# Conditioned transformer block: attention, pooling branch, gated merge and seven-product feed-forward

A Trainium2 kernel in Tile, and a series of changes to it. Each change is traced through the code, then its result is given.

The front half is a Python list `stream` of items with a load, a prep and a go. One loop traces loads and preps ahead of the goes, within the limits of `raw_free` and `ahead`. Each fp32 operand of `products` is split by ScalarE and VectorE into a high and a low FP32r part, and `products` adds three matmuls of those parts into a PSUM tile. Most front-half tiles share the tag `slot` with 65 slots, attention steps run as generators advanced by `tick`, and the conditioning columns are side items spread between the main groups. After `front.close()` the feed-forward layers, apart from the groups of `first_units`, use seven block products per 2 x 2 block multiplication. Dependencies between the traced instructions are tracked on the tiles and turned into semaphore waits.

## The inputs

The reference program's inputs, by name, type and shape:

~~~text
x: float32 [1, 512, 2048]
c: float32 [1, 2048]
w_ada: float32 [1, 2048, 12288]
b_ada: float32 [1, 12288]
norm1_w: float32 [1, 2048]
w_in: float32 [1, 2048, 8192]
q_norm_w: float32 [1, 128]
k_norm_w: float32 [1, 128]
w_pool: float32 [1, 4, 256, 256]
pool_scale: float32 [1, 1024]
w_a_up: float32 [1, 1024, 2048]
w_b_up: float32 [1, 1024, 2048]
w_o: float32 [1, 2048, 2048]
norm2_w: float32 [1, 2048]
w_ff1: float32 [1, 2048, 8192]
w_ff2: float32 [1, 8192, 2048]
~~~

## The kernel

This version passes the check below. Parts that the changes do not touch are left out, as marked.

~~~python
import math
from collections import deque
from contextlib import ExitStack
import concourse.bass as bass
import concourse.tile as tile
from concourse import mybir
from concourse.masks import make_identity
from concourse._compat import with_exitstack
F32 = mybir.dt.float32
F32R = mybir.dt.float32r
AF = mybir.ActivationFunctionType
ALU = mybir.AluOpType
PSUM = bass.MemoryType.PSUM
P = 128
T = 512
D = 2048
KT = D // P
NT = T // P
NH = 8
HD = 128
EPS = 1e-6
WINDOWS = (2, 4, 8, 16)
Q0, K0, V0, GA0, GB0 = 1024, 2048, 3072, 4096, 6144
SLOTS = 65
RAW = 4
RX, SMALL = 8, 12
SPLIT = 5
AHEAD = 4
TAIL = 4
BLOCKS = (1, 1, 2, 2, 2, 2, 2, 2, 2)
EARLY = (0, 1, 1) + (0,) * 6
ON_PE = ((16, 16),) * 3 + ((12, 12),) + ((8, 12),) * 5
PLACES = (None,) + ((4, 6, 7, 2),) * 2 + ((4, 7, 10, 0),) * 6
STAGGER = 9
KEYS = 3
SECOND_V = 1
LATE = (9, 10), (11,), (12, 13, 14, 15)
def f(ap):
    return ap.bitcast(F32)
class Item:
    def __init__(self, go, load=None, prep=None, takes=None, frees=None, ticks=0, makes=None, uses=None):
        self.go, self.load, self.prep, self.takes, self.frees, self.ticks = go, load, prep, takes, frees, ticks
        one = int(go is not None and prep is not None)
        self.makes, self.uses = one if makes is None else makes, one if uses is None else uses
def loads_first(items, n):
    out = []
    for it in items:
        if it.load and len(out) < n:
            out.append(Item(None, it.load, takes=it.takes))
            it.load = it.takes = None
    return out
def spread(main, side, upto=1.0):
    out, n = [], max(1, int(len(main) * upto))
    done = 0
    for i, m in enumerate(main):
        out.append(m)
        want = min(len(side), -(-len(side) * (i + 1) // n))
        out += side[done:want]
        done = want
    return out + side[done:]
def pin_order(tc):
    last = {}
    for ins in list(tc.nc.cur_bb.bb.instructions):
        if type(ins).__name__.startswith("Bass"):
            continue
        if ins.engine in last:
            tc.add_manual_dep(ins, last[ins.engine].name,
# ... lines 68 to 71 left out
def block_kernel(ctx: ExitStack, tc: tile.TileContext, x, c, w_ada, b_ada, norm1_w, w_in, q_norm_w,
# ... lines 73 to 77 left out
    const = ctx.enter_context(tc.tile_pool(name="const", bufs=1))
    dram = ctx.enter_context(tc.tile_pool(name="dram", bufs=1, space=bass.MemoryType.DRAM))
    front = ctx.enter_context(ExitStack())
    fconst = front.enter_context(tc.tile_pool(name="fconst", bufs=1))
    wp = front.enter_context(tc.tile_pool(name="wp", bufs=RAW))
    sl = front.enter_context(tc.tile_pool(name="sl", bufs=SLOTS))
    acc = front.enter_context(tc.tile_pool(name="acc", bufs=4, space=PSUM))
    misc = front.enter_context(tc.tile_pool(name="misc", bufs=1, space=PSUM))
    count = [0]
    def name_of(name):
        count[0] += 1
        return f"{name}_{count[0]}"
    def slot(dtype=F32, name="t"):
        return sl.tile([P, T], dtype, tag="slot", name=name_of(name))
    turn = [0]
    def accum():
        turn[0] += 1
        more = phase["banks"]
        if turn[0] % (4 + more) < 4:
            return acc.tile([P, T], F32, tag="acc", name=name_of("ps"))
        return ps_pool().tile([P, T], F32, tag=phase["tag"], name=name_of("ps"))
    def misc_ps():
        return misc.tile([P, T], F32, tag="misc", name=name_of("pm"))
    def split_into(src, hi, lo, scale=None):
        if scale is None:
            nc.scalar.activation(hi, src, AF.Copy)
            nc.vector.tensor_tensor(lo, src, f(hi), op=ALU.subtract)
        else:
            nc.scalar.activation(hi, src, AF.Copy, scale=scale)
            nc.vector.scalar_tensor_tensor(lo, src, scale, f(hi), op0=ALU.mult, op1=ALU.subtract)
    def split(src, name="s", scale=None):
        hi, lo = slot(F32R, name + "h"), slot(F32R, name + "l")
        split_into(src, hi, lo, scale)
        return hi, lo
# ... lines 112 to 118 left out
    ident = const.tile([P, P], F32, name="ident")
    make_identity(nc, ident)
    ones = fconst.tile([P, P], F32, name="ones")
    nc.gpsimd.memset(ones, 1.0)
    ones_r = fconst.tile([P, P], F32R, name="ones_r")
    nc.vector.tensor_copy(ones_r, ones)
    tri_f = fconst.tile([P, P], F32, name="tri_f")
    nc.gpsimd.affine_select(out=tri_f, in_=ones, pattern=[[-1, P]], compare_op=ALU.is_gt, fill=0.0,
                            base=0, channel_multiplier=1)
    tri = fconst.tile([P, P], F32R, name="tri")
    nc.vector.tensor_copy(tri, tri_f)
    low = fconst.tile([P, P], F32R, name="low")
    nc.vector.tensor_tensor(low, ones, tri_f, op=ALU.subtract)
    rcount = fconst.tile([P, 16], F32, name="rcount")
# ... lines 133 to 135 left out
    def open_pools(sb=None, ps=None, banks=0, tag="more"):
        phase["banks"], phase["tag"], turn[0] = banks, tag, 0
        for kind, args in (("sb", sb), ("ps", ps)):
            if phase[kind] is not None:
                phase[kind][0].close()
                phase[kind] = None
            if args is not None:
                name, bufs = args
                stack = ExitStack()
                kw = {} if kind == "sb" else {"space": PSUM}
                phase[kind] = (stack, stack.enter_context(tc.tile_pool(name=name, bufs=bufs, **kw)))
    def sb_pool():
        return phase["sb"][1]
    def ps_pool():
        return phase["ps"][1]
    open_pools(("rx", RX), ("st", 3), 1, "st")
    def start_ps():
        return ps_pool().tile([P, T], F32, tag="st", name=name_of("st"))
# ... lines 154 to 167 left out
    vaT = fconst.tile([P, P], F32, name="vaT")
    cT = fconst.tile([P, 16], F32, name="cT")
    vbT = fconst.tile([P, 10], F32, name="vbT")
    baT, n1T, n2T = vaT[:, 0:96], vaT[:, 96:112], vaT[:, 112:128]
    psT = vbT[:, 2:10]
    sc = fconst.tile([P, KT], F32, name="sc")
    scz = fconst.tile([P, KT, 32], F32, name="scz")
    nc.gpsimd.memset(scz, 0.0)
    wqk = fconst.tile([P, 1], F32, name="wqk")
    def log_exp():
        nc.scalar.preload_act_table_set("natural_log_exp_and_others")
    def condition():
        pv = misc_ps()
        nc.tensor.transpose(pv[:, 0:16], vc[0:16, :], ident[0:16, 0:16])
        nc.vector.tensor_copy(cT, pv[:, 0:16])
        nc.scalar.activation(sc, cT, AF.Sigmoid)
        log_exp()
        nc.vector.tensor_tensor(sc, sc, cT, op=ALU.mult)
        nc.vector.tensor_copy(scz[:, :, 0:1], sc.rearrange("p (k o) -> p k o", o=1))
    def vectors():
        pv = misc_ps()
        nc.tensor.transpose(pv[:, 0:P], va, ident)
        nc.vector.tensor_copy(vaT, pv[:, 0:P])
        pv = misc_ps()
        nc.tensor.transpose(pv[:, 0:10], vb[0:10, :], ident[0:10, 0:10])
        nc.vector.tensor_copy(vbT, pv[:, 0:10])
        nc.vector.scalar_tensor_tensor(wqk, vbT[:, 0:1], 1.0 / math.sqrt(HD), vbT[:, 1:2],
                                       op0=ALU.mult, op1=ALU.mult)
    a1, sh1, a2, sh2, g2 = (const.tile([P, KT], F32, name=n) for n in ("a1", "sh1", "a2", "sh2", "g2"))
    def rms_rows(ssq, name):
        rv, rr, rt = (const.tile([P, NT], F32, name=name + n) for n in "vrt")
        nc.vector.tensor_reduce(rv, ssq, axis=mybir.AxisListType.X, op=ALU.add)
        nc.vector.tensor_scalar(rv, rv, 1.0 / D, EPS, op0=ALU.mult, op1=ALU.add)
        yield
        rsqrt_table(rv, rr)
        yield
        newton(rv, rr, rt)
        yield
        pr = misc_ps()
        for t in range(NT):
            nc.tensor.matmul(pr[:, t * P:(t + 1) * P], lhsT=rr[:, t:t + 1].broadcast_to([P, P]), rhs=ident,
                             start=True, stop=True)
        yield pr
        rb = slot(name="rb")
        nc.vector.tensor_copy(rb, pr)
        yield rb
# ... lines 214 to 218 left out
    def load_raw(cell, w, k0, nk, c0, width):
# ... lines 220 to 223 left out
        else:
            pool = wp if cell["pool"] == "wp" else sb_pool()
            raw = cell["raw"] = pool.tile([P, 2 * T], F32, tag="raw", name=name_of("raw"))
# ... lines 227 to 232 left out
    def split_tiles():
        return (wp.tile([P, T], F32R, tag="whi", name=name_of("whi"), bufs=SPLIT),
                wp.tile([P, T], F32R, tag="wlo", name=name_of("wlo"), bufs=SPLIT))
    def products(ps, lh, ll, rh, rl, start, stop, **kw):
        nc.tensor.matmul(ps, lhsT=lh, rhs=rh, start=start, stop=False, **kw)
        nc.tensor.matmul(ps, lhsT=lh, rhs=rl, start=False, stop=False, **kw)
        nc.tensor.matmul(ps, lhsT=ll, rhs=rh, start=False, stop=stop, **kw)
    def group(w, c0, act, evac, k_lo, k_hi, w_k0=0, token_major=False, ticks=1, tail=1):
        cells = {}
        ps, items = [None] * 4, []
        for k0 in range(k_lo, k_hi, 2):
            nk = min(2, k_hi - k0)
            cell = {"small": nk == 1}
            def load(k0=k0, nk=nk, cell=cell):
                load_raw(cell, w, w_k0 + k0, nk, c0, T)
            for kk in range(nk):
                def prep(kk=kk, cell=cell):
                    cell[kk] = split_tiles()
                    split_into(cell["raw"][:, kk * T:(kk + 1) * T], *cell[kk])
                def go(k=k0 + kk, kk=kk, cell=cell):
                    cells[k] = cell[kk]
                    if k_hi - tail <= k < k_hi - 1:
                        return
                    last = k == k_hi - 1
                    for i in range(4):
                        if ps[i] is None:
                            ps[i] = accum()
                        cols = slice(i * P, (i + 1) * P)
                        for q in range(k_hi - tail, k_hi) if last else (k,):
                            (wh, wl), (ah, al) = cells[q], act[q]
                            if token_major:
                                products(ps[i], ah[:, cols], al[:, cols], wh, wl, q == k_lo, q == k_hi - 1)
                            else:
                                products(ps[i], wh[:, cols], wl[:, cols], ah, al, q == k_lo, q == k_hi - 1)
                        if last:
                            evac(i, ps[i])
                uses = tail if k0 + kk == k_hi - 1 else 1 if k0 + kk < k_hi - tail else 0
                items.append(Item(go, load if kk == 0 else None, prep, cell if kk == 0 else None,
                                  cell if kk == nk - 1 else None, ticks, uses=uses))
        return items
    def block_group(w, c0, act, evac, k0, nk, token_major):
        cell = {"small": nk == 1}
        def load():
            load_raw(cell, w, k0, nk, c0, T)
        def prep():
# ... lines 278 to 280 left out
        def go(i):
            ps, cols = accum(), slice(i * P, (i + 1) * P)
            for kk in range(nk):
                (wh, wl), (ah, al) = cell[kk], act[k0 + kk]
                if token_major:
                    products(ps, ah[:, cols], al[:, cols], wh, wl, kk == 0, kk == nk - 1)
                else:
                    products(ps, wh[:, cols], wl[:, cols], ah, al, kk == 0, kk == nk - 1)
            evac(i, ps)
        return ([Item(lambda: go(0), load, prep, cell, cell, makes=nk, uses=0)]
                + [Item(lambda i=i: go(i)) for i in (1, 2)] + [Item(lambda: go(3), uses=nk)])
    def do(fn, *args):
        return Item(lambda: fn(*args))
    def ada(section, k0, nk, finish, on_pe=0, extra=None):
        width = nk * P
        col0 = section * D + k0 * P
        per = (T if on_pe else 2 * T) // width
        st, items = {}, []
        for c0 in range(0, KT, per):
            cell = {"small": on_pe > 0}
            def load(c0=c0, cell=cell):
                load_raw(cell, w_ada, c0, per, col0, width)
            def go(c0=c0, cell=cell):
                if c0 == 0 and on_pe:
                    st["ps"] = start_ps()
                for k in range(c0, c0 + per):
                    raw = cell["raw"][:, (k - c0) * width:(k - c0 + 1) * width]
                    if k < on_pe:
                        j = k % 4
                        nc.tensor.matmul(st["ps"][32 * j:32 * (j + 1), 0:width], lhsT=scz[:, k, :], rhs=raw,
                                         start=k < 4, stop=k >= on_pe - 4, tile_position=(0, 32 * j),
                                         skip_group_check=True)
                        continue
                    if k == on_pe:
                        st["sum"] = slot(name="ada")
                    s = st["sum"][:, 0:width]
                    if k == 0:
                        nc.vector.tensor_scalar(s, raw, sc[:, 0:1], None, op0=ALU.mult)
                    else:
                        before = st["ps"][:, 0:width] if k == on_pe else s
                        nc.vector.scalar_tensor_tensor(s, raw, sc[:, k:k + 1], before, op0=ALU.mult, op1=ALU.add)
            if on_pe:
                items.append(Item(go, load, takes=cell, frees=cell))
            else:
                items.append(Item(None, load, go, takes=cell, frees=cell))
        if on_pe:
            def copy():
                if on_pe == KT:
                    st["sum"] = slot(name="ada")
                    nc.scalar.activation(st["sum"][:, 0:width], st["ps"][:, 0:width], AF.Copy)
            return items, [Item(copy)] + [Item(lambda fn=fn: fn(st)) for fn in finish]
        return items + [Item(None, extra if n == 0 else None, lambda fn=fn: fn(st))
                        for n, fn in enumerate(finish)]
    def ada_columns(section, k0, nk, dest, norm=None, on_pe=0):
        def finish(st):
            s, pr = st["sum"], misc_ps()
            for j in range(nk):
                nc.tensor.matmul(pr[:, j:j + 1], lhsT=s[:, j * P:(j + 1) * P], rhs=ones[:, 0:1],
                                 start=True, stop=True)
            bias = baT[:, section * KT + k0:section * KT + k0 + nk]
            o = dest[:, k0:k0 + nk]
            if norm is None:
                nc.vector.tensor_tensor(o, pr[:, 0:nk], bias, op=ALU.add)
            else:
                nc.vector.scalar_tensor_tensor(o, pr[:, 0:nk], 1.0, bias, op0=ALU.add, op1=ALU.add)
                nc.vector.tensor_tensor(o, o, norm[:, k0:k0 + nk], op=ALU.mult)
        return ada(section, k0, nk, ([] if on_pe else [lambda st: None]) + [finish], on_pe)
    def ada_rows(section, kb, dest):
        col0, cell = section * D + kb * T, {}
        def load():
            cell["b"] = slot(name="brow")
            nc.sync.dma_start(cell["b"][0:1, :], b_ada[col0:col0 + T].rearrange("(o n) -> o n", o=1))
        def parts(st):
            s = st["sum"]
            nc.vector.tensor_tensor(s[0:1, :], s[0:1, :], cell["b"][0:1, :], op=ALU.add)
            st["hi"], st["lo"] = split(s, "adr")
        def sums(st):
            pr = st["pr"] = misc_ps()
            nc.tensor.matmul(pr, lhsT=ones_r, rhs=st["hi"], start=True, stop=False)
            nc.tensor.matmul(pr, lhsT=ones_r, rhs=st["lo"], start=False, stop=True)
            dest[kb] = slot(name="gate")
            nc.scalar.activation(dest[kb], pr, AF.Copy)
        return ada(section, 4 * kb, 4, [parts, lambda st: None, lambda st: None, sums], extra=load)
    side, waiting = [], deque()
    clock = {"now": 0, "next": 0}
    def tick():
        clock["now"] += 1
        if waiting and clock["now"] >= clock["next"] and waiting[0][0]():
            _, makers, gap = waiting.popleft()
            side.extend(m() for m in makers)
            clock["next"] = clock["now"] + gap
        for g in list(side):
            try:
                next(g)
            except StopIteration:
                side.remove(g)
    def drain():
        while side or waiting:
            tick()
    def each(fn, args):
        def steps():
            for a in args:
                fn(a)
                yield
        return steps()
    h = [None] * KT
    xT = [slot(name="xT") for _ in range(KT)]
    ssq = const.tile([P, NT, 4], F32, name="ssq")
    condition()
    norm = rms_rows(ssq, "n1")
    for half in range(2):
        ts = (2 * half, 2 * half + 1)
        cols = slice(half * 256, half * 256 + 256)
        for t in ts:
            for j in range(4):
                nc.scalar.activation(slot(name="junk"), xs[t][j], AF.Square, accum_out=ssq[:, t, j:j + 1])
        for k in range(0, KT, 2):
            if half and 4 <= k <= 8:
                next(norm)
            pt = start_ps()
            for kk in range(2):
                for i, t in enumerate(ts):
                    o, kc = kk * 256 + i * P, (k + kk) % 4 * P
                    nc.tensor.transpose(pt[:, o:o + P], xs[t][k // 4][:, kc:kc + P], ident)
            nc.vector.tensor_copy(xT[k][:, cols], pt[:, 0:256])
            if half:
                nc.scalar.activation(xT[k + 1][:, cols], pt[:, 256:512], AF.Copy)
            else:
                nc.vector.tensor_copy(xT[k + 1][:, cols], pt[:, 256:512])
    rb = {}
    rb[1] = list(norm)[-1]
    vectors()
    def make_h(k, apart=False):
        hh, hl = slot(F32R, "hh"), slot(F32R, "hl")
        nc.vector.scalar_tensor_tensor(xT[k], xT[k], a1[:, k:k + 1], rb[1], op0=ALU.mult, op1=ALU.mult)
        if apart:
            yield
        nc.scalar.activation(hh, xT[k], AF.Identity, bias=sh1[:, k:k + 1])
        yield
        nc.vector.scalar_tensor_tensor(hl, xT[k], sh1[:, k:k + 1], f(hh), op0=ALU.add, op1=ALU.subtract)
        h[k] = (hh, hl)
        yield
    first = {n: [None] * 4 for n in ("qk0", "v0", "qk1", "v1")}
    plan = ((("qk0"), (Q0, K0), False), ("v0", V0, True), ("qk1", (Q0 + 256, K0 + 256), False),
            ("v1", V0 + 512, True))
    def add_up(tiles, b):
        def evac(i, ps):
            if b == 0:
                tiles[i] = slot(name="sum")
                nc.scalar.activation(tiles[i], ps, AF.Copy)
            else:
                nc.vector.tensor_tensor(tiles[i], ps, tiles[i], op=ALU.add)
        return evac
    raw_free.update(rx=RX, sl=SMALL)
    stream = []
    starts = [sum(BLOCKS[:b]) for b in range(len(BLOCKS))]
    def ada_block(b, main):
        k0, nk = starts[b], BLOCKS[b]
        g1, (copy1, end1) = ada_columns(1, k0, nk, a1, n1T, on_pe=ON_PE[b][0])
        g0, (copy0, end0) = ada_columns(0, k0, nk, sh1, on_pe=ON_PE[b][1])
        steps = [make_h(k, not main) for k in range(k0, k0 + nk)]
        hs = [do(next, g) for _ in range(2 if main else 3) for g in steps]
        if not main:
            return g1 + [copy1] + g0 + [end1, copy0] + hs[:1] + [end0] + hs[1:]
        n1, e1, e0, early = PLACES[b] if main else (0, 0, 0, 0)
        return (loads_first(main, 4 if EARLY[b] else 0) + spread(main[:n1], g1) + [copy1] + spread(main[n1:e1], g0)
                + [end1, copy0] + main[e1:e0] + [end0] + hs[:early] + spread(main[e0:], hs[early:], 0.6))
    stream += ada_block(0, [])
    lead = len(stream)
    for b, (k0, nk) in enumerate(zip(starts, BLOCKS)):
        main = []
        for n, cols, tm in plan:
            main += block_group(w_in, cols, h, add_up(first[n], b), k0, nk, tm)
        stream += ada_block(b + 1, main) if b + 1 < len(BLOCKS) else main
    OFF = (0, 512, 1024, 896)
    W5 = 1280
# ... lines 457 to 460 left out
    def put(store, key):
        store[key] = [None] * 4
        def evac(i, ps):
            store[key][i] = slot(name="pr")
            nc.scalar.activation(store[key][i], ps, AF.Copy)
        return evac
    def split_v(g):
        vs[g] = [None] * NT
        def one(i):
            vs[g][i] = split(vraw[g][i], "v")
        return each(one, range(NT))
    def keys(p):
        st = kq[p] = {"k": [None, None]}
        kv, rk, kt = (const.tile([P, 8], F32, name=f"{n}{p}") for n in ("kv", "rk", "kt"))
# ... lines 475 to 489 left out
    def wide(dtype=F32, name="w"):
        return sb_pool().tile([P, W5], dtype, tag="at", name=name_of(name))
    def zps(name):
        return ps_pool().tile([P, 1536], F32, tag="z", name=name_of(name))
    def before_query(t):
        for s in range(NT):
            d = t[:, OFF[s]:OFF[s] + P]
            nc.gpsimd.affine_select(out=d, in_=d, pattern=[[1, P]], compare_op=ALU.is_gt, fill=0.0,
                                    base=0, channel_multiplier=-1)
    def head(p, i):
# ... lines 500 to 527 left out
        zs = wide(name="zs")
        for s in range(NT):
            nc.scalar.activation(zs[:, span[s]], z[:, span[s]], AF.Copy,
                                 scale=kq[p]["rk"][:, 4 * i + s:4 * i + s + 1])
        yield
# ... lines 533 to 537 left out
        nc.scalar.activation(t1, t1, AF.Ln, bias=1.0)
        yield
        nl = wide(name="nl")
        nc.vector.scalar_tensor_tensor(nl, zs, 0.0, t1, op0=ALU.max, op1=ALU.add)
        nc.vector.scalar_tensor_tensor(zs, zs, 0.0, t1, op0=ALU.min, op1=ALU.subtract)
        before_query(nl)
        for s in (2, 1):
            o = nl[:, span[s]][:, P:]
            nc.vector.tensor_tensor(o, o, nl[:, span[s + 1]], op=ALU.add)
        yield
        nh, nlo = wide(F32R, "nh"), wide(F32R, "nlo")
        split_into(nl, nh, nlo)
        yield
        suf = zps("suf")
        for s in range(NT):
            o = suf[:, span[s]]
            for j in range(s, min(s + 2, NT)):
                lhs, oo = tri if j == s else low if s else ones_r, o[:, (j - s) * P:]
                nc.tensor.matmul(oo, lhsT=lhs, rhs=nh[:, span[j]], start=j == s, stop=False)
                nc.tensor.matmul(oo, lhsT=lhs, rhs=nlo[:, span[j]], start=False, stop=j == min(s + 1, NT - 1))
        yield
        nc.vector.tensor_tensor(zs, zs, suf[:, 0:W5], op=ALU.subtract)
        yield
        nc.scalar.activation(zs, zs, AF.Exp)
        before_query(zs)
        yield
        ah, al = wide(F32R, "ah"), wide(F32R, "al")
        split_into(zs, ah, al)
        yield
        po = misc_ps()
        for s in range(NT):
            vh, vl = vs[g][s]
            products(po[:, s * P:], vh[:, hc:hc + P], vl[:, hc:hc + P], ah[:, span[s]], al[:, span[s]],
                     s == 0, s == NT - 1)
        yield
        attn[hd] = slot(name="attn")
        nc.scalar.activation(attn[hd], po, AF.Copy)
        yield
    def after_start():
        open_pools(("at", 5), ("zps", 1))
        qk[0], qk[1], vraw[0], vraw[1] = (first[n] for n in ("qk0", "qk1", "v0", "v1"))
        for hd in range(NH):
            p, i = hd // 2, hd % 2
            there = lambda p=p: p in qk and qk[p][3] is not None
            if hd == 0:
                waiting.append((there, [lambda: split_v(0)], 0))
            if i == 0:
                waiting.append((there, [lambda p=p: keys(p)], KEYS))
            if hd == SECOND_V:
                waiting.append((there, [lambda: split_v(1)], 0))
            waiting.append((there, [lambda p=p, i=i: head(p, i)], STAGGER - KEYS * (i == 1)))
    startup = len(stream)
    stream.append(Item(after_start, lambda: raw_free.update(rx=-99, sl=-99)))
    us, pieces = {}, [None] * 8
    yp = [None] * 8
    def pool_steps(g2):
        for i in range(4):
            u, w = us[g2][i], WINDOWS[2 * g2 + i // 2]
# ... lines 596 to 610 left out
    def mix(g):
        cell = {"small": True}
        def load():
            load_raw(cell, w_pool[g], 0, 2, 0, 256)
        def prep():
            cell["w"] = split_tiles()
            split_into(cell["raw"][:, 0:T], *cell["w"])
        def go():
            wh, wl = cell["w"]
            for e in range(2):
                pm = accum()
                for ci in range(2):
                    cols = slice(ci * 256 + e * P, ci * 256 + (e + 1) * P)
                    products(pm, wh[:, cols], wl[:, cols], *pieces[2 * g + ci], ci == 0, ci == 1)
                yp[2 * g + e] = split(pm, "yp", psT[:, 2 * g + e:2 * g + e + 1])
        return [Item(go, load, prep, cell, cell)]
    sig = {}
    def put_sig(kind, j):
# ... lines 629 to 631 left out
        return evac
    def win(cols, evac):
        return group(w_in, cols, h, evac, 0, KT)
    stream += win((Q0 + 512, K0 + 512), put(qk, 2))
# ... lines 636 to 646 left out
    def merged_tile(n):
        return sb_pool().tile([P, T], F32, name=f"merged_{n}")
    def put_ya(j):
        def evac(i, ps):
            n = 4 * j + i
            s = sig.pop(("a", n))
            if merged[n] is None:
                merged[n] = merged_tile(n)
            nc.vector.tensor_tensor(merged[n], ps, s, op=ALU.mult)
        return evac
# ... lines 657 to 669 left out
    def split_attn(i):
        attn_s[i] = split(attn[i], "at")
    def split_merged(n):
        ms[n] = split(merged[n], "ms")
    stream += mix(0) + mix(1)
    stream.append(do(lambda: side.append(pool_steps(1))))
    stream += win(GA0 + 2 * T, put_ga(2))
    stream.append(do(drain))
    stream += mix(2) + mix(3)
    main = []
    main += win(GA0 + 3 * T, put_ga(3))
    for j in range(4):
        main += group(w_a_up, T * j, yp, put_ya(j), 0, 8)
    side_ada = []
    for kb in range(2):
        side_ada += ada_columns(4, 4 * kb, 4, a2, n2T)
        side_ada += ada_columns(3, 4 * kb, 4, sh2)
    stream += spread(main, side_ada)
    main = [do(lambda: side.append(each(split_attn, range(NH))))]
    for j in range(4):
        main += win(GB0 + T * j, put_sig("b", j))
        if j == 3:
            main.append(do(lambda: side.append(each(split_merged, range(12)))))
        main += group(w_b_up, T * j, attn_s, put_yb(j), 0, 8, ticks=2)
    side_ada = []
    for kb in range(4):
        side_ada += ada_rows(2, kb, gate1)
    for kb in range(2, 4):
        side_ada += ada_columns(4, 4 * kb, 4, a2, n2T)
        side_ada += ada_columns(3, 4 * kb, 4, sh2)
    stream += spread(main, side_ada, 0.9)
    stream.append(do(drain))
    stream += [do(split_merged, n) for n in range(12, 16)]
    x2 = [[None] * 4 for _ in range(NT)]
    x2d = dram.tile([T, D], F32, name="x2d")
    xt, xts = [None] * 4, ExitStack()
    ssq2 = const.tile([P, NT, 4], F32, name="ssq2")
    def open_xt():
        pool = xts.enter_context(tc.tile_pool(name="xt", bufs=1, side="right", reuse_waits="tile"))
        for s in range(4):
            xt[s] = pool.tile([P, 2, 4, 256], F32, name=f"xt{s}")
        rb[2] = pool.tile([P, T], F32, name="rbx")
    def load_x2(j):
        def load():
            for t in range(NT):
                x2[t][j] = slot(name="x2")
                nc.sync.dma_start(x2[t][j], x[t * P:(t + 1) * P, T * j:T * (j + 1)])
        return Item(lambda: None, load)
    def put_o(j):
        def evac(t, ps):
# ... lines 720 to 730 left out
    def order(k):
        return (0, 1, 2, 3) if k % 2 else (2, 3, 0, 1)
    def transpose_x2(k, dve=False):
        pt = ps_pool().tile([P, T], F32, tag="pt", name=name_of("pt"))
# ... lines 735 to 745 left out
    def second_norm():
        rv, rr, rt = (const.tile([P, NT], F32, name="n2" + n) for n in "vrt")
# ... lines 748 to 756 left out
        for t in range(NT):
            nc.tensor.matmul(pr[:, t * P:(t + 1) * P], lhsT=rr[:, t:t + 1].broadcast_to([P, P]), rhs=ident,
                             start=True, stop=True)
        scale_x(xt[0][:, 0, :, :], pr)
        nc.vector.tensor_copy(rb[2], pr)
    stream += [do(log_exp), do(lambda: open_pools(None, ("pt", 3), 1, "pt")), do(open_xt)]
    main = []
    for j in range(4):
        items = [load_x2(j)] + group(w_o, T * j, ms, put_o(j), 0, KT, token_major=True, ticks=0,
                                       tail=TAIL if j == 3 else 1)
        if j:
            for n in range(4):
                if 4 * j - 4 + n not in LATE[0] + LATE[1] + LATE[2]:
                    items[4 + 2 * n:4 + 2 * n] = [do(transpose_x2, 4 * j - 4 + n)]
        main += items
    side_ada = []
    for kb in range(4):
        side_ada += ada_columns(5, 4 * kb, 4, g2)
    stream += spread(main, side_ada, 0.9)
    loaded = prepped = ahead = 0
    def load_next():
        nonlocal loaded
        s = stream[loaded]
        if s.load:
            s.load()
        loaded += 1
    def free(cell):
        if cell is not None:
            raw_free[cell["pool"]] += 1
    def prep_next():
        nonlocal prepped, ahead
        s = stream[prepped]
        if s.prep:
            s.prep()
            ahead += s.makes
            free(s.frees)
        prepped += 1
# ... lines 794 to 797 left out
    for i, it in enumerate(stream):
        while loaded <= i:
            load_next()
        while prepped <= i:
            prep_next()
        while loaded < len(stream) and (stream[loaded].takes is None or room(stream[loaded].takes)):
            load_next()
        if it.go:
            it.go()
            ahead -= it.uses
        if not it.prep:
            free(it.frees)
        for _ in range(it.ticks):
            tick()
        while prepped < loaded and ahead < (0 if i < lead - 3 else 1 if i < lead else AHEAD if i < startup else SPLIT - 1):
            prep_next()
    open_pools()
    front.close()
    NP, GROUPS, CH, CP = 8, 32, 8, 4
    FIRST = 3
    HELD = (1, 2, 4, 7, 5, 6, 3)
    B11, B12, B21, B22 = range(4)
    PERIOD = ((1, 0), (7, 0), (3, 1), (6, 0), (2, 0), (5, 0), (4, 0))
    LOADS = {1: ("B11", B11), 7: ("T", B12), 3: ("B22", B22), 2: ("B21", B21)}
    CHAIN = {1: "X", 6: "X", 5: "X", 3: "X", 7: "Z", 4: "Z", 2: "Y"}
    RAWS, RING, EARLIER = 7, 3, 4
    ffl, ffr, ffb = (ctx.enter_context(ExitStack()) for _ in range(3))
    def pool(stack, name, bufs, side="left", **kw):
        return stack.enter_context(tc.tile_pool(name=name, bufs=bufs, side=side, reuse_waits="tile", **kw))
# ... lines 827 to 829 left out
    hd = dram.tile([GROUPS, P, 7, 256], F32, name="hd")
    have = {"raw": RAWS}
    def raw_tile():
        have["raw"] -= 1
        return rawp.tile([P, 2 * T], F32, tag="raw", name=name_of("raw"))
    def split_w(raw):
        hi, lo = (ring.tile([P, 2 * T], F32R, tag=t, name=name_of(t)) for t in ("fhi", "flo"))
        split_into(raw, hi, lo)
        return hi, lo
    S = {}
    def s_tile(i, c):
        S[i, c] = sp.tile([P, 2, CP, 256], F32R, tag=f"S{i}", name=name_of(f"S{i}"))
        return S[i, c]
    class Unit:
        def __init__(self, i, key, src, mm, after=None, before=None):
            self.i, self.key, self.src, self.mm, self.after, self.before = i, key, src, mm, after, before
    def sequence(n, make):
        return [u for t in range(n + 1) for i, behind in PERIOD if 0 <= t - behind < n for u in make(t - behind, i)]
    later = []
    def steps():
        for s in list(later):
            if next(s, s) is s:
                later.remove(s)
    BOTH = slice(0, 2)
    def tiles_of(i, s, a, e):
        return S[i, s // 2][:, a, s % 2 * 2 + e.start:s % 2 * 2 + e.stop, :]
# ... lines 856 to 870 left out
    def split_x(s, blocks, e=BOTH):
        for i, b in blocks:
            nc.scalar.activation(tiles_of(i, s, 0, e), xt[s][:, e, b, :], AF.Copy)
        for i, b in blocks:
            nc.vector.tensor_tensor(tiles_of(i, s, 1, e), xt[s][:, e, b, :], f(tiles_of(i, s, 0, e)),
                                    op=ALU.subtract)
    AS_IS = (1, 1), (2, 2), (3, 0), (4, 3)
# ... lines 878 to 883 left out
    def first_units():
        banks = {}
        def before(m):
            def go():
                s = m // 2
                if m % 2 == 0:
                    if s < 3:
                        scale(s + 1)
                        shift(s + 1)
                    if not s:
                        shift(0)
                    if s:
                        split_x(s - 1, ((7, 0), (6, 1), (5, 3)))
                else:
                    if s < 3:
                        split_x(s + 1, AS_IS)
                    sums_x(s)
                    if s == 2:
                        split_x(0, ((3, 2),))
                        split_x(1, ((3, 2),))
            return go
        def part(wh, wl, at, g, m):
            jobs = []
            for row in range(2):
                if m == 0:
                    banks[g, row] = bank.tile([P, 2, 256], F32, tag="bank", name=name_of("C"))
                for k in range(2):
                    i = ((1, 2), (3, 4))[row][k]
                    hi, lo = (S[i, m // CP][:, a, m % CP, :] for a in range(2))
                    for q in range(2):
                        cols = slice((at + 2 * k + q) * P, (at + 2 * k + q + 1) * P)
                        jobs.append((banks[g, row][:, q, :], wh[:, cols], wl[:, cols], hi, lo, m == k == q == 0,
                                     m == NP - 1 and k == 1))
            if m == g == 0:
                for n in range(3):
                    for ps, lh, ll, rh, rl, new, _ in jobs:
                        nc.tensor.matmul(ps, lhsT=ll if n == 1 else lh, rhs=rl if n == 2 else rh,
                                         start=new and n == 0, stop=False, skip_group_check=True)
            else:
                for job in jobs:
                    products(*job, skip_group_check=True)
        def mm(m):
            def go(wh, wl):
                for g in range(2):
                    part(wh, wl, 4 * g, g, m)
            return go
        def mm2(m):
            def go(wh, wl):
                for e in range(2):
                    part(wh, wl, 4 * e, 2, m + e)
            return go
        def after():
            def relu(g, hr, wait):
                nc.scalar.activation(hr[:, 1:3, :], banks[g, 0], AF.Relu)
                nc.scalar.activation(hr[:, 0:4:3, :], banks[g, 1], AF.Relu)
                later.append(finish(g, hr, wait))
            relu(0, h_tile(0), 0)
            split_x(3, ((7, 0), (6, 1), (5, 3)))
# ... lines 942 to 947 left out
        def src(gm):
            def load(raw, _):
                for i, (g, m) in enumerate(gm):
                    nc.sync.dma_start(raw[:, i * T:(i + 1) * T].rearrange("p (q n) -> p q n", n=P),
                                      w_ff1[g, :, :, m, :].rearrange("q p n -> p q n"))
# ... lines 953 to 961 left out
    def h_tile(g):
        return (pools["evac"] if g % 2 else hrp).tile([P, 8, 256], F32, tag="hr", bufs=1 + g % 2, name=name_of("hr"))
# ... lines 964 to 974 left out
    def ff1_units(first):
        state = {}
        def make(t, i):
            g, st = first + t, state.setdefault(t, {})
            def mm(wh, wl):
                new = i in (1, 7, 2)
                if new:
                    st[CHAIN[i]] = bank.tile([P, T], F32, tag="bank", name=name_of("M"))
                if g == GROUPS - 1 and i in (4, 3):
                    next_first()
                ps = st[CHAIN[i]]
                for m in range(NP):
                    cols = slice(m * P, (m + 1) * P)
                    both = S[i, m // CP][:, :, m % CP, :]
                    nc.tensor.matmul(ps, lhsT=wh[:, cols], rhs=both, start=new and m == 0, stop=False,
                                     skip_group_check=not new)
                    nc.tensor.matmul(ps[:, 256:T], lhsT=wl[:, cols], rhs=both[:, 0, :], start=False, stop=m == NP - 1,
                                     skip_group_check=not new)
            def copy(name):
                st[name] = pools["evac"].tile([P, T], F32, tag="cp", bufs=5, name=name_of(name))
# ... lines 995 to 1002 left out
            def after():
# ... lines 1004 to 1008 left out
                else:
                    if i == 2:
                        st["c"] = pools["evac"].tile([P, 4, T], F32, tag="c", name=name_of("c"))
# ... lines 1012 to 1027 left out
    def next_first():
        i = (1, 7, 6, 2, 5, 4, 3)[len(made)]
        make_s(i, 0)
        made.append(i)
    keep, acc2 = {}, {}
    def hold(k, i):
        tile_ = f(sp.tile([P, 2, CP, 256], F32R, tag=f"S{i}", name=name_of("hold")))
        tile_ = tile_.rearrange("p a m n -> p (a m n)")
        if k < 4:
            for half in range(2):
                v = keep[half, k] = tile_[:, half * 2 * T:(half + 1) * 2 * T].rearrange("p (t n) -> p t n", t=2)
                nc.sync.dma_start(v, x2d[half * 256:(half + 1) * 256, T * k:T * (k + 1)].rearrange(
                    "(t p) n -> p t n", p=P))
        else:
            for j in range(4):
                ps = pools["bank2"].tile([P, 2, T], F32, tag="bank", name=name_of("gate"))
                for n in range(4):
                    nc.tensor.matmul(ps[:, 0, n * P:(n + 1) * P],
                                     lhsT=g2[:, 4 * j + n:4 * j + n + 1].broadcast_to([P, P]),
                                     rhs=ident, start=True, stop=True)
                keep["g", j] = tile_[:, j * T:(j + 1) * T]
                nc.scalar.activation(keep["g", j], ps[:, 0, :], AF.Copy)
    def gated(j):
        return keep["g", j].rearrange("p (o n) -> p o n", o=1).broadcast_to([P, 2, T])
    def put(half, j, a):
        nc.vector.tensor_tensor(a, a, gated(j), op=ALU.mult)
        nc.vector.tensor_tensor(a, keep[half, j], a, op=ALU.subtract if j % 2 else ALU.add)
        store(half, j, a)
    def store(half, j, a):
        nc.sync.dma_start(out[half * 256:(half + 1) * 256, T * j:T * (j + 1)].rearrange("(t p) n -> p t n", p=P), a)
    ff2_state = {}
    def ff2_units(gn, i):
        c, n = divmod(gn, 2)
        st = ff2_state.setdefault(gn, {})
        name = {1: "11", 2: "11", 6: "21", 4: "21", 5: "22", 7: "22", 3: "12"}[i]
        new = i in (1, 7, 2)
        last = gn == 2 * CH - 1 and i == 3
        def open_sums():
            while later:
# ... lines 1067 to 1069 left out
            for m, b in ((1, "12"), (1, "21"), (1, "22"), (0, "12"), (1, "11"), (0, "21"), (0, "22"), (0, "11")):
                acc2[m, b] = accp.tile([P, 2, T], F32, name=f"acc_{m}{b}")
        def mm_of(half):
            def mm(wh, wl):
                if "bank2" not in pools:
                    ffb.close()
                    pools["bank2"] = pool(ffb, "bank2", 4, space=PSUM)
                if half == 0:
                    if gn == 0 and len(made) < 7:
                        next_first()
                    if new:
                        st[CHAIN[i]] = pools["bank2"].tile([P, 2, T], F32, tag="bank", name=name_of("M"))
                    if gn == 2 * CH - 2 and i == 6:
                        a = acc2[1, "12"]
                        nc.vector.tensor_tensor(a, a, gated(3), op=ALU.mult)
                        nc.vector.tensor_tensor(a, keep[0, 3], a, op=ALU.subtract)
                if half and n == 1 and c + 1 < CH:
                    make_s(i, c + 1)
                for t in range(2):
                    for k in range(2):
                        hi, lo = (S[i, c][:, a, 2 * half + k, t * P:(t + 1) * P] for a in range(2))
                        cols = slice(k * T, (k + 1) * T)
                        products(st[CHAIN[i]][:, t, :], hi, lo, wh[:, cols], wl[:, cols], new and half == k == 0,
                                 half == k == 1, skip_group_check=not new)
# ... lines 1094 to 1136 left out
    def add_weights(u, what, q):
        nc.gpsimd.dma_start(raw[u.key, what], u.src(None, q), accum_op=ALU.add)
# ... lines 1139 to 1142 left out
    def prep():
# ... lines 1144 to 1150 left out
        def drop(what):
            del raw[u.key, what]
            have["raw"] += 1
        def add(what):
            nc.vector.tensor_tensor(raw[u.key, "T"], raw[u.key, "T"], raw[u.key, what], op=ALU.add)
        if u.i == 1:
# ... lines 1157 to 1195 left out
_INS = ["x", "c", "w_ada", "b_ada", "norm1_w", "w_in", "q_norm_w", "k_norm_w", "w_pool", "pool_scale",
        "w_a_up", "w_b_up", "w_o", "norm2_w", "w_ff1", "w_ff2"]
_OUTS = [((1, T, D), "float32")]
def kernel(**inputs):
# ... lines 1200 to 1206 left out
    for name in _INS:
# ... lines 1208 to 1214 left out
        args.append(nc.dram_tensor(f"in_{name}_dram", a.shape, _mybir.dt.from_np(a.dtype), kind="ExternalInput").ap())
    for i, (shape, dtype) in enumerate(_OUTS):
        dt = _mybir.dt.from_np(_np.dtype(dtype))
        args.append(nc.dram_tensor(f"out_{i}_dram", shape, dt, kind="ExternalOutput").ap())
# ... lines 1219 to 1224 left out
~~~

## The check

Each version is built for the chip and then run in the instruction-level simulator with its race detector on. The run must end, and the outputs must be finite and agree with the reference within bounds. A version can fail by a data race (a PSUM bank conflict among them), a semaphore race, a deadlock, NaN or inf, wrong values, a read of memory that it has not written, or a refusal by the build. The simulator fills memory that was never written with NaN and refuses most reads of bytes that still belong to an earlier tile. Tile gives a tile its slot at its first write; tiles of one tag take their slots in the order in which the code first writes them, while other ready work may be reordered; a deadlock over slots is found when the kernel is built.

## Change 1, to the kernel above

~~~diff
--- before.py
+++ after.py
@@ -193,7 +193,7 @@
         nc.vector.tensor_copy(vbT, pv[:, 0:10])
         nc.vector.scalar_tensor_tensor(wqk, vbT[:, 0:1], 1.0 / math.sqrt(HD), vbT[:, 1:2],
                                        op0=ALU.mult, op1=ALU.mult)
-    a1, sh1, a2, sh2, g2 = (const.tile([P, KT], F32, name=n) for n in ("a1", "sh1", "a2", "sh2", "g2"))
+    a1, sh1, a2, sh2 = (const.tile([P, KT], F32, name=n) for n in ("a1", "sh1", "a2", "sh2"))
     def rms_rows(ssq, name):
         rv, rr, rt = (const.tile([P, NT], F32, name=name + n) for n in "vrt")
         nc.vector.tensor_reduce(rv, ssq, axis=mybir.AxisListType.X, op=ALU.add)
@@ -361,6 +361,35 @@
             dest[kb] = slot(name="gate")
             nc.scalar.activation(dest[kb], pr, AF.Copy)
         return ada(section, 4 * kb, 4, [parts, lambda st: None, lambda st: None, sums], extra=load)
+    rowd = dram.tile([3, 4, T], F32, name="rowd")
+    turned = const.tile([P, 2, KT // 2], F32, name="turned")
+    def ada_turned(section, kb):
+        n, col0, cell = section - 3, section * D + kb * T, {}
+        def load():
+            cell["b"] = slot(name="brow")
+            nc.sync.dma_start(cell["b"][0:1, :], b_ada[col0:col0 + T].rearrange("(o n) -> o n", o=1))
+        def parts(st):
+            s = st["sum"]
+            if n == 2:
+                nc.vector.tensor_tensor(s[0:1, :], s[0:1, :], cell["b"][0:1, :], op=ALU.add)
+            st["hi"], st["lo"] = split(s, "adr")
+        def sums(st):
+            pr = misc_ps()
+            nc.tensor.matmul(pr, lhsT=ones_r, rhs=st["hi"], start=True, stop=False)
+            nc.tensor.matmul(pr, lhsT=ones_r, rhs=st["lo"], start=False, stop=True)
+            nc.scalar.activation(st["sum"][0:1, :], pr[0:1, :], AF.Copy)
+            nc.gpsimd.dma_start(rowd[n, kb:kb + 1, :], st["sum"][0:1, :])
+            if n < 2:
+                with nc.allow_non_contiguous_dma("a row onto partitions"):
+                    nc.gpsimd.dma_start(turned[:, n, 4 * kb - 8:4 * kb - 4], rowd[n, kb].rearrange("(a p) -> p a", p=P))
+        return ada(section, 4 * kb, 4, [parts, lambda st: None, lambda st: None, sums],
+                   extra=load if n == 2 else None)
+    def second_columns():
+        e, n = slice(KT // 2, KT), KT // 2
+        nc.vector.tensor_tensor(sh2[:, e], turned[:, 0, :], baT[:, 3 * KT + n:4 * KT], op=ALU.add)
+        nc.vector.scalar_tensor_tensor(a2[:, e], turned[:, 1, :], 1.0, baT[:, 4 * KT + n:5 * KT],
+                                       op0=ALU.add, op1=ALU.add)
+        nc.vector.tensor_tensor(a2[:, e], a2[:, e], n2T[:, e], op=ALU.mult)
     side, waiting = [], deque()
     clock = {"now": 0, "next": 0}
     def tick():
@@ -407,14 +436,11 @@
                 nc.scalar.activation(xT[k + 1][:, cols], pt[:, 256:512], AF.Copy)
             else:
                 nc.vector.tensor_copy(xT[k + 1][:, cols], pt[:, 256:512])
+    vectors()
     rb = {}
-    rb[1] = list(norm)[-1]
-    vectors()
-    def make_h(k, apart=False):
+    def make_h(k):
         hh, hl = slot(F32R, "hh"), slot(F32R, "hl")
         nc.vector.scalar_tensor_tensor(xT[k], xT[k], a1[:, k:k + 1], rb[1], op0=ALU.mult, op1=ALU.mult)
-        if apart:
-            yield
         nc.scalar.activation(hh, xT[k], AF.Identity, bias=sh1[:, k:k + 1])
         yield
         nc.vector.scalar_tensor_tensor(hl, xT[k], sh1[:, k:k + 1], f(hh), op0=ALU.add, op1=ALU.subtract)
@@ -438,14 +464,15 @@
         k0, nk = starts[b], BLOCKS[b]
         g1, (copy1, end1) = ada_columns(1, k0, nk, a1, n1T, on_pe=ON_PE[b][0])
         g0, (copy0, end0) = ada_columns(0, k0, nk, sh1, on_pe=ON_PE[b][1])
-        steps = [make_h(k, not main) for k in range(k0, k0 + nk)]
-        hs = [do(next, g) for _ in range(2 if main else 3) for g in steps]
-        if not main:
-            return g1 + [copy1] + g0 + [end1, copy0] + hs[:1] + [end0] + hs[1:]
+        steps = [make_h(k) for k in range(k0, k0 + nk)]
+        hs = [do(next, g) for _ in range(2) for g in steps]
         n1, e1, e0, early = PLACES[b] if main else (0, 0, 0, 0)
         return (loads_first(main, 4 if EARLY[b] else 0) + spread(main[:n1], g1) + [copy1] + spread(main[n1:e1], g0)
                 + [end1, copy0] + main[e1:e0] + [end0] + hs[:early] + spread(main[e0:], hs[early:], 0.6))
+    def row_sums():
+        rb[1] = list(norm)[-1]
     stream += ada_block(0, [])
+    stream[5:5] = [do(row_sums)]
     lead = len(stream)
     for b, (k0, nk) in enumerate(zip(starts, BLOCKS)):
         main = []
@@ -695,11 +722,11 @@
     for kb in range(4):
         side_ada += ada_rows(2, kb, gate1)
     for kb in range(2, 4):
-        side_ada += ada_columns(4, 4 * kb, 4, a2, n2T)
-        side_ada += ada_columns(3, 4 * kb, 4, sh2)
+        side_ada += ada_turned(4, kb)
+        side_ada += ada_turned(3, kb)
     stream += spread(main, side_ada, 0.9)
     stream.append(do(drain))
-    stream += [do(split_merged, n) for n in range(12, 16)]
+    stream += [do(split_merged, n) for n in range(12, 16)] + [do(second_columns)]
     x2 = [[None] * 4 for _ in range(NT)]
     x2d = dram.tile([T, D], F32, name="x2d")
     xt, xts = [None] * 4, ExitStack()
@@ -771,7 +798,7 @@
         main += items
     side_ada = []
     for kb in range(4):
-        side_ada += ada_columns(5, 4 * kb, 4, g2)
+        side_ada += ada_turned(5, kb)
     stream += spread(main, side_ada, 0.9)
     loaded = prepped = ahead = 0
     def load_next():
@@ -809,7 +836,7 @@
             free(it.frees)
         for _ in range(it.ticks):
             tick()
-        while prepped < loaded and ahead < (0 if i < lead - 3 else 1 if i < lead else AHEAD if i < startup else SPLIT - 1):
+        while prepped < loaded and ahead < (0 if i < lead else AHEAD if i < startup else SPLIT - 1):
             prep_next()
     open_pools()
     front.close()
@@ -1040,13 +1067,8 @@
                     "(t p) n -> p t n", p=P))
         else:
             for j in range(4):
-                ps = pools["bank2"].tile([P, 2, T], F32, tag="bank", name=name_of("gate"))
-                for n in range(4):
-                    nc.tensor.matmul(ps[:, 0, n * P:(n + 1) * P],
-                                     lhsT=g2[:, 4 * j + n:4 * j + n + 1].broadcast_to([P, P]),
-                                     rhs=ident, start=True, stop=True)
                 keep["g", j] = tile_[:, j * T:(j + 1) * T]
-                nc.scalar.activation(keep["g", j], ps[:, 0, :], AF.Copy)
+                nc.sync.dma_start(keep["g", j], rowd[2, j:j + 1, :].broadcast_to([P, T]))
     def gated(j):
         return keep["g", j].rearrange("p (o n) -> p o n", o=1).broadcast_to([P, 2, T])
     def put(half, j, a):
~~~

The change sends the second-half `a2`/`sh2` columns and the whole section-5 gate as rows through DRAM `rowd`, drops `g2` and its matmuls in `hold`, and moves the first norm's row sums into `stream`. Two things are to be checked: whether `rb[1]` is set before any `make_h` step reads it, and whether every part of `rowd` and `turned` is written before `hold` and `second_columns` read it.

With `main` empty, `spread` returns its side list whole. `BLOCKS[0]` is 1 and `ON_PE[0]` is (16, 16), so width is 128, `per` is 4, and `g1` and `g0` have four items each. Indices 0 to 3 are `g1`, 4 is `copy1`, 5 to 8 `g0`, 9 to 11 `end1`, `copy0`, `end0`, and 12 and 13 the `make_h` steps. `stream[5:5]` puts `row_sums` at 5 and moves those steps to 13 and 14. All are goes, run by index. Three `next(norm)` calls stop the generator after `newton`, so `list(norm)[-1]` is the tile `rb`, and `rb[1]` exists before its first read.

Each `sums` of sections 3 and 4 is a prep at a lower index than `second_columns`, and `while prepped <= i` traces it first. For kb 2 and 3 the slices are 0:4 and 4:8, for n 0 and 1, which is all of `turned`. Section 5 writes `rowd[2, 0]` to `rowd[2, 3]`, the rows `hold` reads after the stream loop. The Trainium skill's page "DMA: Bandwidth & Descriptors" wants a completion wait between dependent DMAs; `rowd` is a tile, so that wait is generated.

Verdict: it passes the check.

Result: the version passed the check.

## Change 2, on top of change 1

~~~diff
--- before.py
+++ after.py
@@ -568,9 +568,6 @@
         nc.vector.scalar_tensor_tensor(nl, zs, 0.0, t1, op0=ALU.max, op1=ALU.add)
         nc.vector.scalar_tensor_tensor(zs, zs, 0.0, t1, op0=ALU.min, op1=ALU.subtract)
         before_query(nl)
-        for s in (2, 1):
-            o = nl[:, span[s]][:, P:]
-            nc.vector.tensor_tensor(o, o, nl[:, span[s + 1]], op=ALU.add)
         yield
         nh, nlo = wide(F32R, "nh"), wide(F32R, "nlo")
         split_into(nl, nh, nlo)
@@ -578,10 +575,10 @@
         suf = zps("suf")
         for s in range(NT):
             o = suf[:, span[s]]
-            for j in range(s, min(s + 2, NT)):
-                lhs, oo = tri if j == s else low if s else ones_r, o[:, (j - s) * P:]
+            for j in range(s, NT):
+                lhs, oo = tri if j == s else ones_r, o[:, (j - s) * P:]
                 nc.tensor.matmul(oo, lhsT=lhs, rhs=nh[:, span[j]], start=j == s, stop=False)
-                nc.tensor.matmul(oo, lhsT=lhs, rhs=nlo[:, span[j]], start=False, stop=j == min(s + 1, NT - 1))
+                nc.tensor.matmul(oo, lhsT=lhs, rhs=nlo[:, span[j]], start=False, stop=j == NT - 1)
         yield
         nc.vector.tensor_tensor(zs, zs, suf[:, 0:W5], op=ALU.subtract)
         yield
~~~

The change removes the additions that fold later key blocks into `nl`, and instead accumulates every later block into `suf` by matmuls against `ones_r`. Two things are to be checked: whether `tri` and `ones_r` over unfolded blocks give each query column the same suffix sum, and whether each `start` in `suf` leaves intact the sums of other spans in its PSUM bank.

`tri` keeps 1 where the partition exceeds the column, so `tri` against span s gives row m the sum over keys p > m of that block. For s = 1 and 2 the folded form added `tri` over blocks s and later to `low`, the keys p <= m, over the later blocks: every key of each later block counted once; for s = 0 it already used `ones_r`. Now `ones_r` counts every key of blocks s + 1 to 3 directly. Column 0 of span j is query 128j, and `o[:, (j - s) * P:]` starts at that query in span s. The sums agree.

`OFF` places spans 0, 1, 3 and 2 at columns 0, 512, 896 and 1024, 512, 384, 128 and 256 wide. `suf` has three 512-column banks; only the second holds two spans, 1 and 3. The Trainium skill's page "PSUM — Partial Sum Buffer" says that a first matmul clears the bank's written-bits, not its data. The six matmuls of s = 1 are issued before the `start` of s = 3, which overwrites only columns 896 to 1023. Within a span, j = s covers its full width first, so every later matmul adds.

Verdict: it passes the check.

Result: the version passed the check.

## Change 3, on top of change 1

~~~diff
--- before.py
+++ after.py
@@ -930,7 +930,6 @@
                         split_x(1, ((3, 2),))
             return go
         def part(wh, wl, at, g, m):
-            jobs = []
             for row in range(2):
                 if m == 0:
                     banks[g, row] = bank.tile([P, 2, 256], F32, tag="bank", name=name_of("C"))
@@ -939,16 +938,8 @@
                     hi, lo = (S[i, m // CP][:, a, m % CP, :] for a in range(2))
                     for q in range(2):
                         cols = slice((at + 2 * k + q) * P, (at + 2 * k + q + 1) * P)
-                        jobs.append((banks[g, row][:, q, :], wh[:, cols], wl[:, cols], hi, lo, m == k == q == 0,
-                                     m == NP - 1 and k == 1))
-            if m == g == 0:
-                for n in range(3):
-                    for ps, lh, ll, rh, rl, new, _ in jobs:
-                        nc.tensor.matmul(ps, lhsT=ll if n == 1 else lh, rhs=rl if n == 2 else rh,
-                                         start=new and n == 0, stop=False, skip_group_check=True)
-            else:
-                for job in jobs:
-                    products(*job, skip_group_check=True)
+                        products(banks[g, row][:, q, :], wh[:, cols], wl[:, cols], hi, lo, m == k == q == 0,
+                                 m == NP - 1 and k == 1, skip_group_check=True)
         def mm(m):
             def go(wh, wl):
                 for g in range(2):
~~~

The change drops the job list in `part`, so the first block's matmuls are issued per output through `products` rather than in three passes over all outputs. Two things are to be checked: whether the single `start` per `banks[g, row]` still precedes and preserves both `q` halves' sums, and whether the low halves of `S` are written in program order before the matmuls that read them.

`banks[g, row]` is [P, 2, 256] in F32, 512 columns, one 2 KiB bank. Over m, k and q a bank receives 8 x 2 x 2 = 32 calls of `products`, and `m == k == q == 0` is true in one of them, the first. `products` passes `start` only to its first matmul. By the Trainium skill's page "PSUM — Partial Sum Buffer", that matmul clears the written-bits of the whole bank; a later one overwrites where the bit is clear and adds where it is set. The first matmul for q = 1 therefore overwrites its own 256 columns, and all others after the `start` add. No second `start` touches either half.

For m = g = 0 the loop issues 8 x 3 = 24 matmuls on the operands the job list held. `part` traces only `bank.tile` calls and matmuls, so no write of `S` can fall between its reads; the writes that served the three passes precede this call too. In `split_shifted`, which writes the halves that m = g = 0 reads, the low half is a `scalar_tensor_tensor` of `xt`, an `sh2` column and the high half, needing nothing from these matmuls. The tracked dependency holds the first reader until that write is done.

Verdict: it passes the check.

Result: the version passed the check.
